# A change to a kernel

A Trainium2 kernel in raw Bass. Each change is traced through the code before it is run; then its result is given, and at the end why.

## The inputs

From the reference program:

~~~python
D_MODEL = 1024
BATCH = 1
SEQ = 1024
DEPTH = 2
DEC_BATCH = 8
DEC_SEQ = 8
PAST_LEN = 8192
PAGE_SIZE = 128
N_BRANCH = 4
D_BRANCH = D_MODEL // N_BRANCH
N_GROUPS = 4
GROUP_DIM = D_BRANCH // N_GROUPS
CONV_A_W = 3
CONV_B_W = 31
POOL_WINDOWS = (2, 4, 8, 16)
POOL_MAX = 16
CHUNK = 128
D_PLE = 256
D_FF = 2816
N_EXPERTS = 8
TOP_K = 2
D_FF_EXPERT = 3584
N_DENSE = (DEPTH + 1) // 2
N_MOE = DEPTH // 2
EPS = 1e-6
OFF_A_H = 0
OFF_A_B = OFF_A_H + D_BRANCH
OFF_A_C = OFF_A_B + D_BRANCH
OFF_CF_A = OFF_A_C + D_BRANCH
OFF_CF_B = OFF_CF_A + D_BRANCH
OFF_POOL = OFF_CF_B + D_BRANCH
OFF_U = OFF_POOL + D_BRANCH
OFF_V = OFF_U + D_BRANCH
OFF_GATE = OFF_V + D_BRANCH
IN_COLS = OFF_GATE + N_BRANCH * D_MODEL
kernel_name = 'gated_conv_pool_sgu_hybrid_step'
~~~

The reference program's inputs, by name, type and shape:

~~~text
x_prompt: float32 [1, 1024, 1024]
x_sample: float32 [8, 8, 1024]
state_conv_a: float32 [2, 8, 2, 256]
state_conv_b: float32 [2, 8, 30, 256]
state_pool: float32 [2, 8, 15, 256]
p_prompt: float32 [2, 1, 1024, 256]
p_sample: float32 [2, 8, 8, 256]
norm_mix_g: float32 [2, 1024]
w_in: float32 [2, 1024, 6144]
conv_a_w: float32 [2, 3, 256]
conv_b_w: float32 [2, 31, 256]
conv_b_bias: float32 [2, 256]
conv_b_ln_g: float32 [2, 256]
conv_b_ln_b: float32 [2, 256]
pool_w: float32 [2, 4, 64, 64]
pool_scale: float32 [2, 256]
sgu_ln_g: float32 [2, 256]
sgu_ln_b: float32 [2, 256]
sgu_w: float32 [2, 4, 128, 128]
sgu_b: float32 [2, 4, 128]
w_branch: float32 [2, 4, 256, 1024]
w_out: float32 [2, 1024, 1024]
norm_ffn_g: float32 [2, 1024]
ffn_w_gate: float32 [1, 1024, 2816]
ffn_w_up: float32 [1, 1024, 2816]
ffn_w_down: float32 [1, 2816, 1024]
router_w: float32 [1, 1024, 8]
moe_w_gate: float32 [1, 8, 1024, 3584]
moe_w_up: float32 [1, 8, 1024, 3584]
moe_w_down: float32 [1, 8, 3584, 1024]
norm_ple_g: float32 [2, 1024]
ple_w_gate: float32 [2, 1024, 1024]
ple_w_proj: float32 [2, 256, 1024]
final_norm_g: float32 [1024]
~~~

## The kernel

This version passes the check below. Parts that the changes do not touch are left out, as marked.

~~~python
from contextlib import ExitStack
import concourse.bass as bass
from concourse import mybir
F32 = mybir.dt.float32
F32R = mybir.dt.float32r
I32 = mybir.dt.int32
U32 = mybir.dt.uint32
ALU = mybir.AluOpType
ACT = mybir.ActivationFunctionType
AXX = mybir.AxisListType.X
P = 128
D = 1024
KC = D // P
DEPTH = 2
SEQ = 1024
NSEQ, DSEQ = 8, 8
NTOK = SEQ + NSEQ * DSEQ
NT = -(-NTOK // P)
DB = 256
DFF = 2816
NE = 8
DFE = 3584
EPS = 1e-6
BLOCKS = ((0, 384), (384, 384), (768, 320))
GROUPS = 4
# ... lines 26 to 39 left out
RAW, HL, BANKS, LOOK = 2, 4, 6, 3
# ... lines 41 to 43 left out
    def next(self):
        self.n += 1
        return self.sem
    def take(self, k=1):
        self.n += k
        return self.at(self.n)
    def at(self, n, mul=1, div=1):
        v = n // div * mul
        for reg, per in self.terms:
            assert per % div == 0
            v = v + reg * (per // div * mul)
        return v
    def before(self, back, mul=1):
# ... lines 57 to 66 left out
    def do(self, ins, sig=None):
        sig = sig or self.own
        ins.then_inc(sig.next(), 1)
        self.last = (sig, sig.n)
        return self.last
    def sync(self, mark=None):
        sig, n = mark or self.last
        self.eng.wait_ge(sig.sem, sig.at(n))
# ... lines 75 to 96 left out
def build(nc, A, O):
# ... lines 98 to 101 left out
    def at(name, shape, dt, off):
        return nc.alloc_sbuf_tensor_at(name, list(shape), dt, offset=off)
    def sb(name, shape, dt=F32):
        size = 4
        for s in shape[1:]:
            size *= s
        off = place[0]
        place[0] += -(-size // 32) * 32
        names[name] = off
        return at(name, shape, dt, off)
# ... lines 112 to 119 stand in the diff
    IDR = sb("IDR", [P, P], F32R)
    TRIL = sb("TRIL", [P, P])
    ONES = sb("ONES", [P, P])
    PAR = sb("PAR", [P, 4 * 38 + 7 * KC])
    RTOK = sb("RTOK", [P, NT])
    EPSC = sb("EPSC", [P, 1])
# ... lines 126 to 128 left out
    PH = place[0]
    END = nc.sbuf_usable_end
    XHF, XLF = XHI[:].bitcast(F32), XLO[:].bitcast(F32)
    MIXED = at("MIXED", [P, KC, NTOK], F32, PH)
    MLO = at("MLO", [P, KC, NTOK], F32R, PH)
    MHI = at("MHI", [P, KC, NTOK], F32R, PH + 34816)
# ... lines 135 to 146 left out
    V, SWRAW, BDRAW, WT, BD, BIAS, LNG, LNB, ST, PRS, NRS, BNS, MV, VR = sub.values()
    PA, PB, PC = 2, 30, 15
    WA, WB, WC = (p + SEQ + NSEQ * (p + DSEQ) for p in (PA, PB, PC))
    AR1 = PH + 34816
    GLU = at("GLU", [P, 2, WB], F32, AR1)
    SQB = at("SQB", [P, 2, NTOK], F32, AR1)
    up = lambda size: -(-size // 32) * 32
    YB = at("YB", [P, 2, NTOK], F32, AR1 + up(2 * WB * 4))
    AR2 = AR1 + up(2 * WB * 4) + 2 * NTOK * 4
# ... lines 156 to 158 left out
    ZP = at("ZP", [P, 2, WC], F32, AR2)
# ... lines 160 to 163 left out
    SQS = at("SQS", [P, NTOK], F32, PH + 69632)
# ... lines 165 to 174 left out
    PT = at("PT", [P, 2, NTOK], F32, PH + 34816)
# ... lines 176 to 192 left out
    YT = [mo(f"YT{i}", [P, D]) for i in range(2)]
    YT.append(at("YT2", [P, D], F32, PH + 69632))
    RW = mo("RW", [P, KC, NE])
# ... lines 196 to 200 left out
    SS = mo("SS", [P, NT, NE])
    CS = mo("CS", [P, NT, NE])
    TM = mo("TM", [P, NT, NE])
# ... lines 204 to 213 left out
    LROW = at("LROW", [1, 6, NJ], F32, lo)
# ... lines 215 to 220 stand in the diff
    assert SLOTS * NJ * 4 <= 4096 and lo + up(24 * NJ) + up(16 * SLOTS) + 4 * SLOTS <= PH + 80000 <= END - 4 * NE
    XS = nc.dram_tensor("sorted_rows", [PAIRS + CAP, D], F32).ap()
    YS = nc.dram_tensor("expert_rows", [PAIRS + CAP, D], F32).ap()
    PS = es.enter_context(nc.psum_tensor("PS", [P, 8, 512], F32))
    S = {n: sem(n) for n in (
# ... lines 226 to 232 stand in the diff
    mix_l = lambda l: [("col", l)] * 4 + [("col", l)] * 4 + [("col", l)] * 3 + [("col", l)] * 4 + [("col", l)] * 1 + [("col", l)] * 8
# ... lines 234 to 239 left out
    R_CB, R_CA, R_BIAS, R_LG, R_LB, R_PS = 0, 31, 34, 35, 36, 37
# ... lines 241 to 245 left out
        t0, n = BLOCKS[j]
# ... lines 247 to 256 left out
    def tokens(j):
        return min(P, NTOK - j * P)
# ... lines 259 to 266 left out
    Q_FFN = 3 * KC + 6 + 12 + 48 + 18 + 48 + 6 + 48 + 48 + 24
# ... lines 268 to 273 stand in the diff
        return steps[:1], steps[1:5], steps[1 + 4 * loops:]
    def spacer(eng):
        eng.sem_inc(S["spacer"], 1)
    def load_p(q, l):
        for j in range(NT):
            n = tokens(j)
            src = A["p_prompt"][l, 0, j * P:(j + 1) * P, :] if j < NT - 1 else A["p_sample"][l].rearrange("s t d -> (s t) d")
            q.dma_start(PTOK[0:n, j, :], src).then_inc(S["p_loaded"], 16)
    block = es.enter_context(nc.Block())
    @block.sync
    def _(sp):
# ... lines 285 to 304 left out
        def cols(w, c0, n=DB):
# ... lines 306 to 315 left out
        for l in range(DEPTH):
            w_in = A["w_in"][l]
            wb = A["w_branch"][l]
            def gate_project(br):
                for j in range(4):
                    load(cols(w_in, OFF_GATE + br * D + j * DB))
                    load_pw(cols(wb[br], j * DB))
                    q.n += 12
                    pw_end.append(q.at(q.n))
# ... lines 325 to 343 left out
            if l == 0:
                wg, wu, wd = (A[n][0] for n in ("ffn_w_gate", "ffn_w_up", "ffn_w_down"))
                wdr = wd.rearrange("(f p) n -> p f n", p=P)
                def step(kind, g, i=0):
                    if kind == "GU":
                        load(cols(wg, i * 512 + g * DB))
                        load(cols(wu, i * 512 + g * DB))
                    else:
                        load(wdr[:, bass.ds(i * 4 + g * 2, 2), :])
# ... lines 353 to 360 left out
                for s in tail:
# ... lines 362 to 367 stand in the diff
                wu = A["moe_w_up"][0].rearrange("e (k p) n -> p (e k) n", p=P)
# ... lines 369 to 374 left out
                        def step(kind, g, i=0):
                            if kind == "GU":
                                load(wg[:, bass.ds(e * KC, KC), bass.ds(i * 512 + g * DB, DB)])
                                load(wu[:, bass.ds(e * KC, KC), bass.ds(i * 512 + g * DB, DB)])
                            else:
                                load(wd[:, bass.ds(e * NF + i * 4 + g * 2, 2), :])
# ... lines 381 to 400 left out
    def _(g):
# ... lines 402 to 415 stand in the diff
        g.affine_select(out=IDF[:], in_=IDF[:], compare_op=ALU.not_equal, fill=1.0, base=0, pattern=[[-1, P]],
                        channel_multiplier=1).then_inc(S["consts"], 1)
        g.affine_select(out=TRIL[:], in_=TRIL[:], compare_op=ALU.is_ge, fill=0.0, base=0, pattern=[[1, P]],
# ... lines 419 to 424 stand in the diff
            for b in range(NSEQ):
                g.dma_start(BDRAW[8 * b:8 * b + 8, :, 8 * b:8 * b + 8], A["sgu_w"][l][:, 0:8, 0:8].rearrange("g t s -> t g s")
                            ).then_inc(S["sgu_loaded"], 16)
            for q in range(GROUPS):
                g.dma_start(BIAS[64 * (q % 2):64 * (q % 2) + 64, q // 2, :], A["sgu_b"][l, q, :].partition_broadcast(64)
                            ).then_inc(S["sgu_loaded"], 16)
# ... lines 431 to 450 left out
        for _ in range(24 + 4):
# ... lines 452 to 463 left out
        for _ in range(4):
# ... lines 465 to 467 left out
        for _ in range(24 + 4 - 2):
# ... lines 469 to 509 left out
        for _ in range(2):
            fold()
    @block.tensor
    def _(pe):
        unit, q, m, pw = Count(), Count(S["mm_done"]), Count(S["misc_done"]), Count()
        split = Count()
        def use(n=1):
            pe.wait_ge(S["lo_ready"], unit.at(unit.n + n))
        def open_bank():
            wait(pe, S["evicted"], q.before(BANKS - 1))
            return q.n % BANKS
        def misc_bank():
            wait(pe, S["misc_free"], m.before(1))
            if m.terms:
                spacer(pe)
            return 6 + m.n % 2
# ... lines 526 to 534 left out
        def column_unit(HI, LO, first_use=None):
            use()
            slot = unit.n % HL
            for t0, n in BLOCKS:
                b = open_bank()
# ... lines 540 to 560 stand in the diff
                    use()
                    slot = unit.n % HL
                    for t0, n in BLOCKS:
# ... lines 564 to 569 stand in the diff
                            pe.wait_ge(S[f"pw_ready{pw.n % 2}"], (pw.n // 2 + 1) * 16)
# ... lines 571 to 604 left out
        def down(hi, lo, blocks, after=lambda d: None):
# ... lines 606 to 618 left out
        for block, (t0, n) in enumerate(BLOCKS):
# ... lines 620 to 627 left out
            if block == 0:
                pe.wait_ge(S["par_loaded"], 16 * (7 + 12))
# ... lines 630 to 633 left out
                pe.transpose(PS[:, b, 152:152 + 7 * KC], NRS[:], IDF[0:7 * KC, 0:7 * KC]).then_inc(m.next(), 1)
# ... lines 635 to 653 stand in the diff
            b = misc_bank()
# ... lines 655 to 689 left out
            pe.wait_ge(S["yb_ready"], l + 1)
            for t0, n in BLOCKS:
                b = misc_bank()
                for k in range(2):
# ... lines 694 to 706 stand in the diff
            pe.wait_ge(S["pbd_loaded"], 64 * (l + 1))
            for c in range(2):
                for t0, n in BLOCKS:
# ... lines 710 to 732 stand in the diff
# ... lines 733 to 736 left out
# ... lines 737 to 765 stand in the diff
                hs.n = W_MOE
# ... lines 767 to 791 left out
                            def step(kind, g, after=lambda d: None):
                                if kind == "GU":
                                    for _ in range(4):
                                        use()
                                        b = open_bank()
                                        product(b, rows, unit.n % HL, lambda k: XSH[:, k, 0:rows], lambda k: XSL[:, k, 0:rows]).then_inc(q.next(), 1)
                                        unit.n += 1
                                else:
                                    pe.wait_ge(S["split_done"], hs.take(2))
                                    down(EHI[g % 2], ELO[g % 2], ((0, rows),), after)
# ... lines 802 to 822 left out
                for j in range(NT):
                    n = tokens(j)
                    pe.wait_ge(S["combined"], j + 1)
                    for h in range(2):
                        b = misc_bank()
                        dst = PS[:, b, 0:4 * P].rearrange("p (k t) -> p k t", k=4)[:, :, 0:n]
                        pe.matmul(dst, IDR[:], XHI[:, 4 * h:4 * h + 4, j * P:j * P + n], start=True, stop=False)
                        pe.matmul(dst, IDR[:], XLO[:, 4 * h:4 * h + 4, j * P:j * P + n], start=False, stop=False)
                        for k in range(4):
# ... lines 832 to 838 stand in the diff
                    b = misc_bank()
                    for j in range(t0 // P, -(-(t0 + n) // P)):
# ... lines 841 to 853 stand in the diff
                b = open_bank()
# ... lines 855 to 859 left out
    def _(act):
        halves, q, m = Count(S["hi_ready"]), Count(), Count()
        fold, req, split = Count(), Count(S["act_done"]), Count(S["split_hi"])
        kp = [0, kinds]
        def convert(misc=False):
            kind, norm = kp[1][kp[0] // 2]
            kp[0] += 1
            half, tile = halves.n % 2, halves.n // 2
            if norm is not None:
                if half == 0:
                    fold.n += 1
                act.wait_ge(S["folded"], fold.at(fold.n))
            else:
                act.wait_ge(S[f"raw_ready{tile % RAW}"], halves.at(halves.n, 16, 4) + 16)
            if misc:
                act.wait_ge(S["misc_done"], m.at(m.n))
            elif q.n:
                act.wait_ge(S["mm_done"], q.at(q.n))
            act.activation(WHI[halves.n % HL][:], raw_view(tile % RAW, half, kind), ACT.Copy).then_inc(halves.next(), 1)
        def serve(f):
            act.wait_ge(S["act_req"], req.at(req.n + 1))
            f().then_inc(req.next(), 1)
        def split_x(src, j, dst, t0, n, square=True):
            act.wait_ge(S["split_req"], split.at(split.n + 1))
            ins = act.activation(dst, src, ACT.Copy)
# ... lines 885 to 899 stand in the diff
                    convert()
                q.n += 3
        def states_out_act(sample, prompt, pad, lots):
            for h in range(lots + 1):
                act.wait_ge(S["stage_full"], so.take())
                n = NSEQ * pad // lots if h < lots else pad
                dst = sample.rearrange("s r c -> (s r) c")[h * n:(h + 1) * n, :] if h < lots else prompt
                act.dma_start(dst, OUTST[0:n, :]).then_inc(S["stage_out"], 16)
        so = Count()
        act.wait_ge(S["consts"], 3)
        for t0, n in BLOCKS:
# ... lines 911 to 919 left out
        for _ in range(LOOK):
            convert()
        for l in range(DEPTH):
# ... lines 923 to 948 left out
# ... lines 949 to 957 stand in the diff
            m.n += 2
# ... lines 959 to 977 stand in the diff
                            convert()
# ... lines 979 to 1006 left out
                for s in tail:
                    step(*s, last=(s == tail[-1]))
# ... lines 1009 to 1015 stand in the diff
# ... lines 1016 to 1045 left out
                            def step(kind, g, between=lambda: None):
                                if kind == "GU":
                                    for f in range(2):
                                        conv()
                                        q.n += 1
                                        serve(lambda: act.activation(EG[:, f, 0:rows], EG[:, f, 0:rows], ACT.Silu))
                                    for f in range(2):
                                        conv()
                                        q.n += 1
                                        act.wait_ge(S["split_req"], split.at(split.n + 1))
                                        act.activation(EHI[g % 2][:, f, 0:rows], T[split.n % 2][:, 0:rows], ACT.Copy).then_inc(split.next(), 1)
                                else:
                                    conv()
                                    between()
                                    q.n += KC
                                    conv()
# ... lines 1062 to 1091 left out
                for j in range(NT):
# ... lines 1093 to 1095 left out
                    for h in range(2):
                        act.wait_ge(S["misc_done"], m.at(m.n + 1))
                        act.sem_inc(S["spacer"], 1)
                        src = PS[:, 6 + m.n % 2, 0:4 * P].rearrange("p (k t) -> p k t", k=4)[:, :, 0:n]
                        act.activation(XHI[:, 4 * h:4 * h + 4, j * P:j * P + n], src, ACT.Copy)
                        if j or h:
                            act.wait_ge(S["split_done"], split.at(split.n - 1))
# ... lines 1103 to 1111 stand in the diff
                for t0, n in BLOCKS:
# ... lines 1113 to 1115 left out
                    act.activation(T[2 + split.n % 2][:, 0:n], XNEW[:, d, t0:t0 + n], ACT.Square).then_inc(split.next(), 1)
            if l == 0:
# ... lines 1118 to 1124 stand in the diff
            dst = O["y_p"][0, j * P:(j + 1) * P, :] if j < NT - 1 else O["y_s"].rearrange("s t d -> (s t) d")
            act.dma_start(dst, YOUT[j % 2][0:n, :]).then_inc(S[f"outputs{j % 2}"], 16)
        act.wait_ge(S["outputs0"], 16 * ((NT + 1) // 2))
        act.wait_ge(S["outputs1"], 16 * (NT // 2))
        act.wait_ge(S["stage_out"], 16 * 7 * DEPTH)
        act.wait_ge(S["v_out"], 32 * DEPTH)
    @block.vector
    def _(dve):
        v = Engine(dve, S["dve_own"])
        conv, q, m = Count(S["lo_ready"]), Count(S["evicted"]), Count(S["misc_free"])
        req, split = Count(S["act_req"]), Count(S["split_done"])
        sreq = Count(S["split_req"])
        kp = [0, kinds]
        def convert():
            kind, norm = kp[1][kp[0] // 2]
            kp[0] += 1
            dve.wait_ge(S["hi_ready"], conv.at(conv.n + 1))
            s = conv.n % HL
            v.do(dve.tensor_tensor(WLO[s][:], raw_view(conv.n // 2 % RAW, conv.n % 2, kind), WHI[s][:].bitcast(F32), ALU.subtract), conv)
        def main_ready():
            dve.wait_ge(S["mm_done"], q.at(q.n + 1))
            return PS[:, q.n % BANKS, :]
        def misc_ready():
            dve.wait_ge(S["misc_done"], m.at(m.n + 1))
            return PS[:, 6 + m.n % 2, :]
# ... lines 1150 to 1164 left out
        def split_x(d, j, src, low=True):
# ... lines 1166 to 1184 stand in the diff
            dve.wait_ge(S["act_done"], req.at(req.n))
        bg = [iter(())]
# ... lines 1187 to 1195 stand in the diff
                    v.do(dve.tensor_tensor(t, ps[:, 0:n], RSTD[:, t0:t0 + n], ALU.mult), q)
# ... lines 1197 to 1200 left out
                    dve.wait_ge(S["act_done"], req.at(req.n))
                    dst = MIXED[:, d, t0:t0 + n]
# ... lines 1203 to 1205 left out
                    else:
                        mk = v.do(dve.tensor_tensor(t, ps[:, 0:n], t, ALU.mult), q)
# ... lines 1208 to 1213 stand in the diff
                ps = main_ready()
# ... lines 1215 to 1264 left out
        for j, (t0, n) in enumerate(BLOCKS):
# ... lines 1266 to 1283 left out
        for _ in range(LOOK):
            convert()
        for l in range(DEPTH):
# ... lines 1287 to 1296 left out
            for c in range(2):
                convert()
# ... lines 1299 to 1305 stand in the diff
                ps = misc_ready()
                v.do(dve.tensor_scalar(V[0:n, j, :], ps[0:n, 0:DB], RTOK[0:n, j:j + 1], None, ALU.mult), m)
                v.sync()
# ... lines 1309 to 1334 stand in the diff
            ps = misc_ready()
# ... lines 1336 to 1343 left out
                         m if (c, h) == (1, 1) else None)
# ... lines 1345 to 1350 stand in the diff
                dve.wait_ge(S["act_done"], req.at(req.n))
# ... lines 1352 to 1369 left out
            dve.sem_inc(S["br_d"], 1)
# ... lines 1371 to 1416 left out
            dve.sem_inc(S["br_a"], 1)
# ... lines 1418 to 1421 left out
            dve.sem_inc(S["yb_ready"], 1)
# ... lines 1423 to 1429 left out
            dve.sem_inc(S["lnsq_ready"], 1)
# ... lines 1431 to 1448 stand in the diff
            dve.sem_inc(S["br_b"], 1)
# ... lines 1450 to 1485 left out
            dve.sem_inc(S["pooled"], 1)
            for c in range(2):
                for t0, n in BLOCKS:
                    ps = misc_ready()
# ... lines 1490 to 1503 stand in the diff
                for j, (t0, n) in enumerate(BLOCKS):
# ... lines 1505 to 1509 left out
                    v.sync()
# ... lines 1511 to 1519 stand in the diff
                def step(kind, g, last=False):
# ... lines 1521 to 1573 left out
            else:
# ... lines 1575 to 1577 left out
                v.do(dve.tensor_tensor(TRIS[:], TRIL[:], IDF[:], ALU.subtract))
# ... lines 1579 to 1586 stand in the diff
                                       RTOK[:, 0:full].unsqueeze(2).to_broadcast([P, full, NE]), ALU.mult))
# ... lines 1588 to 1614 left out
                dve.sem_inc(S["counts_ready"], 1)
# ... lines 1616 to 1630 left out
# ... lines 1631 to 1645 stand in the diff
                ACTIVE, PLACE, EXPERT, ROW, OTHER, SIZE = range(6)
                for p_ in range(EXTRA + 1):
                    dst = further(SIZE, p_) if p_ else firsts(SIZE)
# ... lines 1649 to 1688 left out
# ... lines 1689 to 1694 stand in the diff
# ... lines 1695 to 1812 left out
# ... lines 1813 to 1825 stand in the diff
# ... lines 1826 to 1844 left out
            if l == 0:
                sreq.n += KC
                dve.sem_inc(S["split_req"], KC)
        norm_tokens()
        dve.sem_inc(req.next(), 1)
        dve.wait_ge(S["act_done"], req.at(req.n))
        v.do(dve.reciprocal(RTOK[:], RTOK[:]))
        v.sync()
        dve.wait_ge(S["gain_loaded"], 16)
        for j in range(NT):
            n = tokens(j)
# ... lines 1856 to 1887 left out
~~~

## The check

Each version is built for the chip and then run in the instruction-level simulator with its race detector on. The run must end, and the outputs must be finite and agree with the reference within bounds. A version can fail by a data race, a semaphore race, a deadlock, NaN or inf, wrong values, a read of memory that it has not written, or a refusal by the build. The simulator fills memory that was never written with NaN and refuses most reads of bytes that still belong to an earlier tile.

## Change 1, to the kernel above

~~~diff
--- before.py
+++ after.py
@@ -112,8 +112,10 @@
     XHI = sb("XHI", [P, KC, NTOK], F32R)
     XLO = sb("XLO", [P, KC, NTOK], F32R)
     WRAW = [sb(f"WRAW{i}", [P, 2048]) for i in range(RAW)]
-    WHI = [sb(f"WHI{i}", [P, KC, P], F32R) for i in range(HL)]
-    WLO = [sb(f"WLO{i}", [P, KC, P], F32R) for i in range(HL)]
+    WHI_RING = sb("WHI", [P, HL, KC, P], F32R)
+    WLO_RING = sb("WLO", [P, HL, KC, P], F32R)
+    WHI = [WHI_RING[:, i] for i in range(HL)]
+    WLO = [WLO_RING[:, i] for i in range(HL)]
     RSTD = sb("RSTD", [P, NTOK])
     T = [sb(f"T{i}", [P, 384]) for i in range(4)]
     IDF = sb("IDF", [P, P])
@@ -215,6 +217,8 @@
     LSEL = at("LSEL", [1, SLOTS, NJ], F32, PH + 73984)
     LOUT = at("LOUT", [1, 4, SLOTS], F32, up(lo + 24 * NJ))
     SLI = at("SLI", [1, SLOTS], F32, lo + up(24 * NJ) + up(16 * SLOTS))
+    RWH = at("RWH", [P, KC, NE], F32R, PH + 12288 + 1024)
+    RWL = at("RWL", [P, KC, NE], F32R, PH + 12288 + 2048)
     TRIS = at("TRIS", [P, P], F32, PH + 12288)
     YG = [[at(f"YG{i}{k}", [P, D], F32, PH + 8192 * i + 4096 * k) for k in range(2)] for i in range(3)]
     TC = [at(f"TC{i}", [P, 4, P], F32, PH + 24576 + 2048 * i) for i in range(2)]
@@ -226,7 +230,7 @@
         "raw_ready0", "raw_ready1", "folded", "hi_ready", "lo_ready", "pw_ready0", "pw_ready1",
         "mm_done", "evicted", "misc_done", "misc_free", "act_req", "act_done", "split_req", "split_hi", "split_done",
         "dve_own", "act_own", "pool_own", "consts", "x_loaded0", "x_loaded1", "x_loaded2", "weighted", "gain_loaded", "par_loaded", "prs_loaded", "sgu_zeroed", "st_loaded", "sgu_loaded", "pbd_loaded", "pads_clear",
-        "rstd_ready", "sq_ready", "sgu_weights", "v_ready", "br_a", "br_b", "br_c", "br_d", "yb_ready", "lnsq_ready", "pooled",
+        "diag_ready", "sq_ready", "sgu_weights", "v_ready", "br_a", "br_b", "br_c", "br_d", "yb_ready", "lnsq_ready", "pooled",
         "stage_full", "stage_out", "outputs0", "outputs1", "tok_ready", "p_loaded", "p_ready", "mixed_ready", "rows_ready", "rows_gone0", "rows_gone1", "tri_ready",
         "counts_ready", "items_ready", "scattered", "xg_ready", "xg_used", "xs_ready", "ys_full", "ys_out", "gathered0", "gathered1", "gathered2", "gather_used", "combined",
         "xnew_ready", "y_full", "v_out", "par_ready", "rw_loaded", "phase_clear", "spacer")}
@@ -268,6 +272,7 @@
     Q_LAST_DOWN = Q_FFN + 12 + 36 * (FFN_GROUPS - 1)
     W_FFN = 3 * KC + KC + 3 * KC
     W_MIX1 = W_FFN + 6 * FFN_GROUPS + 3 * KC + 3 * KC
+    MERGE_EARLY = (AR2 + up(2 * WC * 4) - (PH + 34816)) // (NTOK * 4)
     W_MOE = W_MIX1 + KC + KC + 3 * KC
     def ffn_schedule(n, loops):
         steps = list(groups(n))
@@ -362,6 +367,7 @@
                     step(*s)
                 q.n += 36 * FFN_GROUPS
             else:
+                q.n += 2 * NT
                 sp.wait_ge(S["items_ready"], 1)
                 n_items = sp.value_load(ITEMS[0:1, L_NUM:L_NUM + 1], min_val=NE, max_val=SLOTS)
                 wg = A["moe_w_gate"][0].rearrange("e (k p) n -> p (e k) n", p=P)
@@ -402,14 +408,6 @@
         pool = Engine(g, S["pool_own"])
         tile = Count()
         kp = [0]
-        for j in range(7):
-            src = (A["norm_mix_g"][j % 2] if j < 2 else A["norm_ffn_g"][j % 2] if j < 4 else A["norm_ple_g"][j % 2] if j < 6
-                   else A["final_norm_g"])
-            g.dma_start(NRS[j * KC:(j + 1) * KC, :], src.rearrange("(k p) -> k p", p=P)).then_inc(S["par_loaded"], 16)
-        for l in range(DEPTH):
-            for r, n, src in ((R_CB, 31, A["conv_b_w"][l]), (R_CA, 3, A["conv_a_w"][l]), (R_BIAS, 1, A["conv_b_bias"][l:l + 1]),
-                              (R_LG, 1, A["conv_b_ln_g"][l:l + 1]), (R_LB, 1, A["conv_b_ln_b"][l:l + 1]), (R_PS, 1, A["pool_scale"][l:l + 1])):
-                g.dma_start(PRS[r:r + n, l, :], src).then_inc(S["par_loaded"], 16)
         g.memset(IDF[:], 0.0).then_inc(S["pool_own"], 1)
         g.memset(TRIL[:], 1.0).then_inc(S["pool_own"], 1)
         g.wait_ge(S["pool_own"], 2)
@@ -419,6 +417,14 @@
                         channel_multiplier=-1).then_inc(S["consts"], 1)
         g.iota(FIXT[:], pattern=[[0, 2], [1, 16]], base=1, channel_multiplier=0,
                allow_small_or_imprecise_dtypes=True).then_inc(S["consts"], 1)
+        for j in range(7):
+            src = (A["norm_mix_g"][j % 2] if j < 2 else A["norm_ffn_g"][j % 2] if j < 4 else A["norm_ple_g"][j % 2] if j < 6
+                   else A["final_norm_g"])
+            g.dma_start(NRS[j * KC:(j + 1) * KC, :], src.rearrange("(k p) -> k p", p=P)).then_inc(S["par_loaded"], 16)
+        for l in range(DEPTH):
+            for r, n, src in ((R_CB, 31, A["conv_b_w"][l]), (R_CA, 3, A["conv_a_w"][l]), (R_BIAS, 1, A["conv_b_bias"][l:l + 1]),
+                              (R_LG, 1, A["conv_b_ln_g"][l:l + 1]), (R_LB, 1, A["conv_b_ln_b"][l:l + 1]), (R_PS, 1, A["pool_scale"][l:l + 1])):
+                g.dma_start(PRS[r:r + n, l, :], src).then_inc(S["par_loaded"], 16)
         def layer_params(l):
             g.wait_ge(S["sgu_zeroed"], l + 1)
             g.dma_start(SWRAW[:], A["sgu_w"][l].rearrange("g t s -> t g s")).then_inc(S["sgu_loaded"], 16)
@@ -540,21 +546,23 @@
                 product(b, n, slot, lambda k: HI[:, k, t0:t0 + n], lambda k: LO[:, k, t0:t0 + n],
                         first_use if t0 == 0 else None).then_inc(q.next(), 1)
             unit.n += 1
-        def stats():
-            rs.n += 1
-            pe.wait_ge(S["sq_ready"], sq.take())
-            for t0, n in BLOCKS:
-                b = misc_bank()
-                pe.matmul(PS[:, b, 0:n], ONES[:], SQS[:, t0:t0 + n], start=True, stop=True).then_inc(m.next(), 1)
-        def rstd_tokens():
-            pe.wait_ge(S["rstd_ready"], rs.n)
+        def token_sums(*parts):
             b = misc_bank()
             for j in range(NT):
                 n = tokens(j)
-                ins = pe.matmul(PS[0:n, b, j:j + 1], RSTD[:, j * P:j * P + n], IDF[:, 0:1], start=True, stop=True)
+                for x, part in enumerate(parts):
+                    ins = pe.matmul(PS[0:n, b, j:j + 1], part[:, j * P:j * P + n], ONES[:, 0:1], start=(x == 0), stop=(x == len(parts) - 1))
             ins.then_inc(m.next(), 1)
-        sq, rs = Count(), Count()
-        def gate_project(ready, count, Y):
+        def stats():
+            pe.wait_ge(S["sq_ready"], sq.take())
+            token_sums(SQS)
+        def spread():
+            pe.wait_ge(S["diag_ready"], diag.take())
+            for j, (t0, n) in enumerate(BLOCKS):
+                b = misc_bank()
+                pe.matmul(PS[:, b, 0:n], ONES[:], T[j][:, 0:n], start=True, stop=True).then_inc(m.next(), 1)
+        sq, diag = Count(), Count()
+        def gate_project(ready, count, Y, after_first=lambda: None):
             pe_ready = [False]
             for j in range(4):
                 for h in range(2):
@@ -564,6 +572,7 @@
                         b = open_bank()
                         product(b, n, slot, lambda k: XHI[:, k, t0:t0 + n], lambda k: XLO[:, k, t0:t0 + n]).then_inc(q.next(), 1)
                         if not pe_ready[0]:
+                            after_first()
                             pe.wait_ge(S[ready], count)
                             pe_ready[0] = True
                         if h == 0 and t0 == 0:
@@ -635,19 +644,19 @@
         for l in range(DEPTH):
             stats()
             column_unit(XHI, XLO, first_use=(W_MIX1 if l else None))
+            spread()
             column_unit(XHI, XLO)
-            rstd_tokens()
             use(2)
             for j in range(NT):
                 n = tokens(j)
                 b = misc_bank()
-                for h in range(2):
-                    s = (unit.n + h) % HL
-                    for k in range(KC):
-                        xh, xl = XHI[:, k, j * P:j * P + n], XLO[:, k, j * P:j * P + n]
-                        pe.matmul(PS[0:n, b, h * P:(h + 1) * P], xh, WHI[s][:, k, :], start=(k == 0), stop=False)
-                        pe.matmul(PS[0:n, b, h * P:(h + 1) * P], xl, WHI[s][:, k, :], start=False, stop=False)
-                        ins = pe.matmul(PS[0:n, b, h * P:(h + 1) * P], xh, WLO[s][:, k, :], start=False, stop=(k == KC - 1))
+                pair = slice(unit.n % HL, unit.n % HL + 2)
+                dst = PS[0:n, b, 0:DB].rearrange("p (h c) -> p h c", h=2)
+                for k in range(KC):
+                    xh, xl = XHI[:, k, j * P:j * P + n], XLO[:, k, j * P:j * P + n]
+                    pe.matmul(dst, xh, WHI_RING[:, pair, k, :], start=(k == 0), stop=False)
+                    pe.matmul(dst, xl, WHI_RING[:, pair, k, :], start=False, stop=False)
+                    ins = pe.matmul(dst, xh, WLO_RING[:, pair, k, :], start=False, stop=(k == KC - 1))
                 ins.then_inc(m.next(), 1)
             unit.n += 2
             pe.wait_ge(S["sgu_loaded"], 16 * (1 + NSEQ + GROUPS + 2) * (l + 1))
@@ -694,13 +703,10 @@
                     ins = pe.matmul(PS[:, b, 0:n], ONES[:], YB[:, k, t0:t0 + n], start=(k == 0), stop=(k == 1))
                 ins.then_inc(m.next(), 1)
             column_unit(XHI, XLO)
+            pe.wait_ge(S["lnsq_ready"], l + 1)
+            token_sums(SQB[:, 0, :], SQB[:, 1, :])
             column_unit(XHI, XLO)
-            pe.wait_ge(S["lnsq_ready"], l + 1)
-            for t0, n in BLOCKS:
-                b = misc_bank()
-                for k in range(2):
-                    ins = pe.matmul(PS[:, b, 0:n], ONES[:], SQB[:, k, t0:t0 + n], start=(k == 0), stop=(k == 1))
-                ins.then_inc(m.next(), 1)
+            spread()
             states_out(ZP, YP, PC)
             gate_project("br_b", l + 1, YB)
             pe.wait_ge(S["pooled"], l + 1)
@@ -710,23 +716,24 @@
                     b = misc_bank()
                     pe.matmul(PS[:, b, 0:n], PBD[:, c, :], YP[:, c, t0:t0 + n], start=True, stop=True).then_inc(m.next(), 1)
             gate_project("br_c", l + 1, YP)
-            pe.wait_ge(S["mixed_ready"], l + 1)
-            for _ in range(KC):
-                column_unit(MHI, MLO)
+            for d in range(KC):
+                column_unit(MHI, MLO, first_use=(W_FFN if l == 0 else W_MOE) - 3 * KC - KC if d == 0 else None)
             stats()
             if l == 0:
                 hs = Count()
-                def step(kind, g):
+                def step(kind, g, first=False):
                     if kind == "GU":
-                        for _ in range(4):
+                        for u in range(4):
                             column_unit(XHI, XLO)
+                            if first and u == 0:
+                                spread()
                     else:
                         pe.wait_ge(S["split_done"], hs.take(2 * 3))
                         down(HHI[g % 2], HLO[g % 2], BLOCKS)
                 hs.n = W_FFN
                 head, body, tail = ffn_schedule(FFN_GROUPS, FFN_LOOP)
                 for s in head:
-                    step(*s)
+                    step(*s, first=True)
                 with pe.Fori(0, FFN_LOOP) as i:
                     cs = [unit, q, hs]
                     per = {unit: 12, q: 2 * (12 + 24), hs: 12}
@@ -737,29 +744,34 @@
                 for s in tail:
                     step(*s)
             else:
-                rstd_tokens()
                 pe.wait_ge(S["tri_ready"], 1)
                 b = misc_bank()
                 for j in range(NT):
                     n = tokens(j)
                     for k in range(KC):
-                        pe.matmul(PS[0:n, b, j * NE:(j + 1) * NE], XHF[:, k, j * P:j * P + n], RW[:, k, :], start=(k == 0), stop=False)
-                        ins = pe.matmul(PS[0:n, b, j * NE:(j + 1) * NE], XLF[:, k, j * P:j * P + n], RW[:, k, :], start=False, stop=(k == KC - 1))
+                        xh, xl, dst = XHI[:, k, j * P:j * P + n], XLO[:, k, j * P:j * P + n], PS[0:n, b, j * NE:(j + 1) * NE]
+                        pe.matmul(dst, xh, RWH[:, k, :], start=(k == 0), stop=False)
+                        pe.matmul(dst, xl, RWH[:, k, :], start=False, stop=False)
+                        ins = pe.matmul(dst, xh, RWL[:, k, :], start=False, stop=(k == KC - 1))
                 ins.then_inc(m.next(), 1)
-                pe.wait_ge(S["counts_ready"], 1)
-                b = misc_bank()
-                for j in range(NT):
-                    pe.matmul(PS[:, b, j * NE:(j + 1) * NE], TRIS[:], SS[:, j, :], start=True, stop=False)
-                    pe.matmul(PS[:, b, j * NE:(j + 1) * NE], ONES[:], CS[:, j, :], start=False, stop=True)
-                pe.matmul(PS[:, b, NT * NE:(NT + 1) * NE], ONES[:], TM[:, 0, :], start=True, stop=True).then_inc(m.next(), 1)
-                for j in range(NT):
+                def rows(j):
                     n = tokens(j)
                     for h in range(2):
-                        b = misc_bank()
+                        b = open_bank()
                         for k in range(4):
                             pe.matmul(PS[0:n, b, k * P:(k + 1) * P], XHI[:, 4 * h + k, j * P:j * P + n], IDR[:], start=True, stop=False)
                             ins = pe.matmul(PS[0:n, b, k * P:(k + 1) * P], XLO[:, 4 * h + k, j * P:j * P + n], IDR[:], start=False, stop=True)
-                        ins.then_inc(m.next(), 1)
+                        ins.then_inc(q.next(), 1)
+                for j in range(2):
+                    rows(j)
+                pe.wait_ge(S["counts_ready"], 1)
+                b = misc_bank()
+                flat = lambda t: t[:].rearrange("p j e -> p (j e)")
+                pe.matmul(PS[:, b, 0:NT * NE], TRIS[:], flat(SS), start=True, stop=False)
+                pe.matmul(PS[:, b, 0:NT * NE], ONES[:], flat(CS), start=False, stop=True)
+                pe.matmul(PS[:, b, NT * NE:(NT + 1) * NE], ONES[:], TM[:, 0, :], start=True, stop=True).then_inc(m.next(), 1)
+                for j in range(2, NT):
+                    rows(j)
                 pe.wait_ge(S["items_ready"], 1)
                 n_items = pe.value_load(ITEMS[0:1, L_NUM:L_NUM + 1], min_val=NE, max_val=SLOTS)
                 hs = Count()
@@ -832,7 +844,6 @@
                             c0 = (4 * h + k) * P
                             ins = pe.matmul(PS[:, b, k * P:k * P + n], YG[j % 3][0][0:n, c0:c0 + P], IDF[0:n, 0:n], start=False, stop=(k == 3))
                         ins.then_inc(m.next(), 1)
-            stats()
             pe.wait_ge(S["p_loaded"], 16 * NT * (l + 1))
             for c in range(2):
                 for t0, n in BLOCKS:
@@ -841,13 +852,9 @@
                         w = tokens(j)
                         ins = pe.transpose(PS[:, b, j * P - t0:j * P - t0 + w], PTOK[0:w, j, c * P:(c + 1) * P], IDF[0:w, 0:w])
                     ins.then_inc(m.next(), 1)
-            gate_project("p_ready", l + 1, PT)
-        pe.wait_ge(S["sq_ready"], sq.take())
-        b = misc_bank()
-        for j in range(NT):
-            n = tokens(j)
-            ins = pe.matmul(PS[0:n, b, j:j + 1], SQS[:, j * P:j * P + n], ONES[:, 0:1], start=True, stop=True)
-        ins.then_inc(m.next(), 1)
+            stats()
+            gate_project("p_ready", l + 1, PT, after_first=spread)
+        stats()
         for j in range(NT):
             n = tokens(j)
             for h in range(2):
@@ -885,15 +892,15 @@
             if square:
                 ins = act.activation(T[2 + split.n % 2][:, 0:n], src, ACT.Square)
             ins.then_inc(split.next(), 1)
-        def norm_sqrt():
-            serve(lambda: act.activation(RSTD[:], RSTD[:], ACT.Sqrt, bias=EPSC[:], scale=1.0 / D))
-        def sigmoid_steps(flush=0):
+        def norm_sqrt(count=D):
+            serve(lambda: act.activation(RTOK[:], RTOK[:], ACT.Sqrt, bias=EPSC[:], scale=1.0 / count))
+        def sigmoid_steps(after=lambda d: None):
             for u in range(KC):
-                if u < KC - flush:
-                    convert()
+                convert()
                 for j, (t0, n) in enumerate(BLOCKS):
                     serve(lambda: act.activation(T[req.n % 2][:, 0:n], T[req.n % 2][:, 0:n], ACT.Sigmoid))
                     q.n += 2
+                after(u)
         def plain(units, flush=0):
             for u in range(units):
                 if u < units - flush:
@@ -949,9 +956,10 @@
             plain(2)
             sigmoid_steps()
             m.n += 3
-            plain(2)
-            m.n += 3
-            serve(lambda: act.activation(SQB[:, 0, :], SQB[:, 0, :], ACT.Sqrt, bias=EPSC[:], scale=1.0 / DB))
+            plain(1)
+            norm_sqrt(DB)
+            plain(1)
+            m.n += 1 + 3
             act.wait_ge(S["act_req"], req.at(req.n + 1))
             act.activation(YB[:, 0, :], YB[:, 0, :], ACT.Silu, bias=par(l, 0, R_LB), scale=par(l, 0, R_LG))
             act.activation(YB[:, 1, :], YB[:, 1, :], ACT.Silu, bias=par(l, 1, R_LB), scale=par(l, 1, R_LG)).then_inc(req.next(), 1)
@@ -959,19 +967,22 @@
             states_out_act(O["c_s"][l], O["c_p"][l, 0], PC, 1)
             sigmoid_steps()
             m.n += 6
-            sigmoid_steps()
-            for d in range(KC):
+            def merge_high(d):
                 act.wait_ge(S["split_req"], split.at(split.n + 1))
                 act.activation(MHI[:, d, :], MIXED[:, d, :], ACT.Copy).then_inc(split.next(), 1)
+            sigmoid_steps(after=lambda d: merge_high(d) if d < MERGE_EARLY else None)
+            for d in range(MERGE_EARLY, KC):
+                merge_high(d)
             for d in range(KC):
                 if not (l == 1 and d >= KC - LOOK):
                     convert()
                 for t0, n in BLOCKS:
                     split_x(T[split.n % 2][:, 0:n], 0, XHI[:, d, t0:t0 + n], t0, n)
                 q.n += 3
-            m.n += 3
+            m.n += 1
             norm_sqrt()
             if l == 0:
+                m.n += 3
                 def step(kind, g, last=False):
                     if kind == "GU":
                         for f in range(2):
@@ -1009,7 +1020,8 @@
             else:
                 for k in range(2):
                     serve(lambda: act.activation(TW[:, k, :], TW[:, k, :], ACT.Sigmoid))
-                m.n += 1 + 2 + 2 * NT
+                m.n += 2
+                q.n += 2 * NT
                 act.wait_ge(S["items_ready"], 1)
                 n_items = act.value_load(ITEMS[0:1, L_NUM:L_NUM + 1], min_val=NE, max_val=SLOTS)
                 cs = [halves, q, m, req, split]
@@ -1103,9 +1115,9 @@
                             act.sem_inc(S["spacer"], 1)
                         act.activation(TC[h][:, :, 0:n], src, ACT.Square).then_inc(split.next(), 1)
                         m.n += 1
+            m.n += 6 + 1
+            norm_sqrt()
             m.n += 3
-            norm_sqrt()
-            m.n += 6
             for d in range(KC):
                 if not (l == 1 and d >= KC - LOOK):
                     convert()
@@ -1118,7 +1130,7 @@
                 for d in range(KC):
                     act.wait_ge(S["split_req"], split.at(split.n + 1))
                     act.activation(XHI[:, d, :], XNEW[:, d, :], ACT.Copy).then_inc(split.next(), 1)
-        serve(lambda: act.activation(RTOK[:], RTOK[:], ACT.Sqrt, bias=EPSC[:], scale=1.0 / D))
+        norm_sqrt()
         for j in range(NT):
             n = tokens(j)
             act.wait_ge(S["y_full"], j + 1)
@@ -1166,19 +1178,33 @@
             dve.sem_inc(sreq.next(), 1)
             finish_x()
             pending.append((d, j, src, sreq.n, low))
-        def norm():
-            for t0, n in BLOCKS:
-                ps = misc_ready()
-                v.do(dve.tensor_copy(RSTD[:, t0:t0 + n], ps[:, 0:n]), m)
-            request()
-            v.do(dve.reciprocal(RSTD[:], RSTD[:]), rst)
-            v.sync()
-        rst = Count(S["rstd_ready"])
         def norm_tokens():
             ps = misc_ready()
             v.do(dve.tensor_copy(RTOK[:, 0:NT - 1], ps[:, 0:NT - 1]))
             v.do(dve.tensor_copy(RTOK[0:64, NT - 1:NT], ps[0:64, NT - 1:NT]), m)
-            v.sync()
+            request()
+            v.do(dve.reciprocal(RTOK[:], RTOK[:]))
+            v.sync()
+        def diagonals():
+            for j, (t0, n) in enumerate(BLOCKS):
+                whole = n // P
+                dst = T[j][:, 0:whole * P].rearrange("p (j t) -> p j t", t=P)
+                c0 = t0 // P
+                v.do(dve.tensor_tensor(dst, IDF[:].unsqueeze(1).to_broadcast([P, whole, P]),
+                                       RTOK[:, c0:c0 + whole].unsqueeze(2).to_broadcast([P, whole, P]), ALU.mult))
+                if n % P:
+                    v.do(dve.tensor_scalar(T[j][:, whole * P:n], IDF[:, 0:n % P], RTOK[:, c0 + whole:c0 + whole + 1], None, ALU.mult))
+            v.sync()
+            dve.sem_inc(S["diag_ready"], 1)
+        def spread_rstd():
+            for t0, n in BLOCKS:
+                ps = misc_ready()
+                v.do(dve.tensor_copy(RSTD[:, t0:t0 + n], ps[:, 0:n]), m)
+            v.sync()
+        def norm():
+            norm_tokens()
+            diagonals()
+            spread_rstd()
         def request():
             v.sync()
             dve.sem_inc(req.next(), 1)
@@ -1187,9 +1213,14 @@
         def background(k):
             for _ in range(k):
                 next(bg[0], None)
-        def gate_project(br_first, br_pulls):
+        def merge_low(d):
+            dve.wait_ge(S["split_hi"], split.at(split.n + 1))
+            v.do(dve.tensor_tensor(MLO[:, d, :], MIXED[:, d, :], MHI[:, d, :].bitcast(F32), ALU.subtract), split)
+        def gate_project(br_first, br_pulls, merge=False):
             for d in range(KC):
                 convert()
+                if merge and 1 <= d <= MERGE_EARLY:
+                    merge_low(d - 1)
                 for t0, n in BLOCKS:
                     ps = main_ready()
                     t = T[req.n % 2][:, 0:n]
@@ -1208,6 +1239,8 @@
                         v.sync(mk)
                         v.do(dve.tensor_tensor(dst, dst, t, ALU.add))
                         v.sync()
+                if merge:
+                    dve.sem_inc(sreq.next(), 1)
         def padded_unit(buf, pad, c, times=False, tmp=[0]):
             convert()
             for j, (t0, n) in enumerate(BLOCKS):
@@ -1299,7 +1332,6 @@
                 for t0, n in BLOCKS:
                     ps = main_ready()
                     v.do(dve.tensor_tensor(UB[:, c, t0:t0 + n], ps[:, 0:n], RSTD[:, t0:t0 + n], ALU.mult), q)
-            norm_tokens()
             convert()
             for j in range(NT):
                 n = tokens(j)
@@ -1309,26 +1341,6 @@
                 v.do(dve.bn_stats(BNS[0:n, j, :], V[0:n, j, :]))
                 v.sync()
                 v.do(dve.bn_aggr(MV[0:n, j, :], BNS[0:n, j, :]))
-            v.sync()
-            dve.sem_inc(req.next(), 1)
-            dve.wait_ge(S["act_done"], req.at(req.n))
-            v.do(dve.reciprocal(VR[:], VR[:]))
-            v.sync()
-            for j in range(NT):
-                n = tokens(j)
-                v.do(dve.tensor_scalar(V[0:n, j, :], V[0:n, j, :], MV[0:n, j, 0:1], VR[0:n, j:j + 1], ALU.subtract, ALU.mult))
-            v.sync()
-            dve.wait_ge(S["sgu_loaded"], 16 * (1 + NSEQ + GROUPS + 2) * (l + 1))
-            for j in range(NT):
-                n = tokens(j)
-                v.do(dve.tensor_tensor(V[0:n, j, :], V[0:n, j, :], LNG[0:n, :], ALU.mult))
-            v.sync()
-            for j in range(NT):
-                n = tokens(j)
-                v.do(dve.tensor_tensor(V[0:n, j, :], V[0:n, j, :], LNB[0:n, :], ALU.add))
-            v.sync()
-            dve.sem_inc(S["v_ready"], 1)
-            convert()
             ps = misc_ready()
             v.do(dve.tensor_tensor(WT[:], ps.rearrange("p (g t) -> p g t", g=GROUPS), TRIL[:].unsqueeze(1).to_broadcast([P, GROUPS, P]),
                                    ALU.mult), m)
@@ -1345,6 +1357,26 @@
             ps = misc_ready()
             v.do(dve.tensor_copy(KEEP[:], ps[:, 0:272]), m)
             v.sync()
+            v.sync()
+            dve.sem_inc(req.next(), 1)
+            dve.wait_ge(S["act_done"], req.at(req.n))
+            v.do(dve.reciprocal(VR[:], VR[:]))
+            v.sync()
+            for j in range(NT):
+                n = tokens(j)
+                v.do(dve.tensor_scalar(V[0:n, j, :], V[0:n, j, :], MV[0:n, j, 0:1], VR[0:n, j:j + 1], ALU.subtract, ALU.mult))
+            v.sync()
+            dve.wait_ge(S["sgu_loaded"], 16 * (1 + NSEQ + GROUPS + 2) * (l + 1))
+            for j in range(NT):
+                n = tokens(j)
+                v.do(dve.tensor_tensor(V[0:n, j, :], V[0:n, j, :], LNG[0:n, :], ALU.mult))
+            v.sync()
+            for j in range(NT):
+                n = tokens(j)
+                v.do(dve.tensor_tensor(V[0:n, j, :], V[0:n, j, :], LNB[0:n, :], ALU.add))
+            v.sync()
+            dve.sem_inc(S["v_ready"], 1)
+            convert()
             for c in range(2):
                 padded_unit(GLU, PB, c)
                 dve.sem_inc(req.next(), 1)
@@ -1431,18 +1463,15 @@
             v.do(dve.memset(ZP[:, :, 0:PC], 0.0))
             for c in range(2):
                 v.do(dve.tensor_copy(pad_sample(ZP, c, PC)[:, :, 0:PC], KEEP[:, c * 120:c * 120 + 120].rearrange("p (s t) -> p s t", s=NSEQ)))
-            for c in range(2):
-                padded_unit(ZP, PC, c)
+            padded_unit(ZP, PC, 0)
+            norm_tokens()
+            diagonals()
+            padded_unit(ZP, PC, 1)
             for t0, n in BLOCKS:
                 ps = misc_ready()
-                v.do(dve.tensor_copy(SQB[:, 0, t0:t0 + n], ps[:, 0:n]), m)
-            v.sync()
-            dve.sem_inc(req.next(), 1)
-            dve.wait_ge(S["act_done"], req.at(req.n))
-            v.do(dve.reciprocal(SQB[:, 0, :], SQB[:, 0, :]))
-            v.sync()
-            for c in range(2):
-                v.do(dve.tensor_tensor(YB[:, c, :], YB[:, c, :], SQB[:, 0, :], ALU.mult))
+                for c in range(2):
+                    y = YB[:, c, t0:t0 + n]
+                    v.do(dve.tensor_tensor(y, y, ps[:, 0:n], ALU.mult), m if c else None)
             v.sync()
             dve.sem_inc(req.next(), 1)
             dve.wait_ge(S["act_done"], req.at(req.n))
@@ -1490,14 +1519,10 @@
                     v.do(dve.tensor_scalar(YP[:, c, t0:t0 + n], ps[:, 0:n], par(l, c, R_PS), None, ALU.mult), m)
             v.sync()
             dve.sem_inc(S["br_c"], 1)
-            gate_project(False, 0)
-            for d in range(KC):
-                dve.sem_inc(sreq.next(), 1)
-            for d in range(KC):
-                dve.wait_ge(S["split_hi"], sreq.at(sreq.n - KC + d + 1))
-                v.do(dve.tensor_tensor(MLO[:, d, :], MIXED[:, d, :], MHI[:, d, :].bitcast(F32), ALU.subtract), split)
-            v.sync()
-            dve.sem_inc(S["mixed_ready"], 1)
+            gate_project(False, 0, merge=True)
+            for d in range(MERGE_EARLY, KC):
+                merge_low(d)
+            v.sync()
             for d in range(KC):
                 if not (l == 1 and d >= KC - LOOK):
                     convert()
@@ -1511,9 +1536,9 @@
                     split_x(d, j, t)
             finish_x()
             dve.sem_inc(sqc.next(), 1)
-            norm()
             dve.wait_ge(S["stage_out"], 16 * stage.n)
             if l == 0:
+                norm()
                 for d in range(KC):
                     v.do(dve.tensor_tensor(ACC[:, d, :], XHF[:, d, :], XLF[:, d, :], ALU.add))
                 v.sync()
@@ -1579,8 +1604,13 @@
                 v.do(dve.memset(LG[:], 0.0))
                 dve.wait_ge(S["rw_loaded"], 16)
                 v.do(dve.tensor_tensor(RW[:], RW[:], gain(3).unsqueeze(2).to_broadcast([P, KC, NE]), ALU.mult))
+                v.sync()
+                v.do(dve.tensor_copy(RWH[:], RW[:]))
+                v.sync()
+                v.do(dve.tensor_tensor(RWL[:], RW[:], RWH[:].bitcast(F32), ALU.subtract))
+                v.sync()
+                dve.sem_inc(S["tri_ready"], 1)
                 norm_tokens()
-                dve.sem_inc(S["tri_ready"], 1)
                 ps = misc_ready()
                 full, rest = NT - 1, tokens(NT - 1)
                 v.do(dve.tensor_tensor(LG[:, 0:full, :], ps[:, 0:full * NE].rearrange("p (j e) -> p j e", e=NE),
@@ -1631,15 +1661,6 @@
                 v.sync()
                 v.do(dve.tensor_copy(POSI[:], POSF[:]))
                 v.sync()
-                for j in range(NT):
-                    n = tokens(j)
-                    if j >= 2:
-                        dve.wait_ge(S[f"rows_gone{j % 2}"], 32 * (j // 2))
-                    for h in range(2):
-                        ps = misc_ready()
-                        v.do(dve.tensor_scalar(YT[j % 2][0:n, h * 512:h * 512 + 512], ps[0:n, :], RTOK[0:n, j:j + 1], None, ALU.mult), m)
-                    v.sync()
-                    dve.sem_inc(S["rows_ready"], 1)
                 lrow = lambda r: LROW[0:1, r, :]
                 further = lambda r, p_: LROW[0:1, r, 0:NE * EXTRA].rearrange("o (e x) -> o e x", x=EXTRA)[:, :, p_ - 1]
                 firsts = lambda r: LROW[0:1, r, NE * EXTRA:NJ]
@@ -1689,6 +1710,15 @@
                 v.do(dve.tensor_copy(ITEMS[0:1, L_NUM:L_NUM + 1], LOUT[0:1, 3, 0:1]))
                 v.sync()
                 dve.sem_inc(S["items_ready"], 1)
+                for j in range(NT):
+                    n = tokens(j)
+                    if j >= 2:
+                        dve.wait_ge(S[f"rows_gone{j % 2}"], 32 * (j // 2))
+                    for h in range(2):
+                        ps = main_ready()
+                        v.do(dve.tensor_scalar(YT[j % 2][0:n, h * 512:h * 512 + 512], ps[0:n, :], RTOK[0:n, j:j + 1], None, ALU.mult), q)
+                    v.sync()
+                    dve.sem_inc(S["rows_ready"], 1)
                 n_items = dve.value_load(ITEMS[0:1, L_NUM:L_NUM + 1], min_val=NE, max_val=SLOTS)
                 cs = [conv, q, m, req, split, sreq, v.own]
                 per = {conv: 2 * len(item_kinds), q: 12 * MOE_GROUPS, m: 14, req: 2 * MOE_GROUPS, split: KC + 2 * MOE_GROUPS,
@@ -1813,13 +1843,13 @@
                 sreq.n += 2 * NT
                 dve.sem_inc(S["split_req"], 2 * NT)
                 dve.sem_inc(sqc.next(), 1)
-            norm()
             for c in range(2):
                 for t0, n in BLOCKS:
                     ps = misc_ready()
                     v.do(dve.tensor_copy(PT[:, c, t0:t0 + n], ps[:, 0:n]), m)
             v.sync()
             dve.sem_inc(S["p_ready"], 1)
+            norm()
             for d in range(KC):
                 if not (l == 1 and d >= KC - LOOK):
                     convert()
~~~

### Trace

1. Hunks in order.
- WHI/WLO become views of two rings.
- RWH and RWL are added at PH+13312 and PH+14336.
- `rstd_ready` gives way to `diag_ready`; `MERGE_EARLY` is new; SP adds `q.n += 2 * NT`.
- Pool issues the parameter DMAs after the constants.
- PE: `token_sums`, `stats` and `spread` replace the three-block sums and `rstd_tokens`. V uses paired matmuls. The layer-norm sum, merge, router and counts matmuls change; `rows` moves from banks 6-7 to banks 0-5; the PLE sum moves and the final sum becomes `stats()`.
- ACT: `norm_sqrt` acts on RTOK; `merge_high` runs inside the sigmoid steps; `m` and `q` counts shift; the final Sqrt becomes `norm_sqrt()`.
- DVE: `norm_tokens` gains a request and a reciprocal. `diagonals`, `spread_rstd` and `merge_low` are new. The V normalization, rows and PLE norm move, and `mixed_ready` is no longer incremented.

2. Rings. `pair = slice(unit.n % HL, unit.n % HL + 2)` must not wrap past 4. In layer 0, two column units precede it, so the slice is 2:4. The other counts shown add units in twos, so the start is 0 or 2 and stays inside. The moving operand is [128, 2, 128] and the output is 256 fp32 in one bank. One `start=(k == 0)` now opens both halves, which matches the PSUM rule of the Trainium skill that a start clears the whole bank for the quadrants written. No fault there.

3. `token_sums`. For each j the parts run back to back, with start on the first. The start for j=1 clears the written bits but not column 0's data, and column 0 is complete by then. `SQB[:, 0, :]` and `SQB[:, 1, :]` are guarded by `lnsq_ready`. The order is sound.

4. `diagonals`. The blocks are 384, 384 and 320 wide. For j=2, `whole` is 2 and `n % P` is 64, so T[2][:, 256:320] takes column 8 of RTOK. Does `RTOK[64:128, 8]` hold NaN? IDF is zero there, yet NaN times zero would spread through ONES. The only copy shown fills 0:64, and any initializing write is in left-out lines. The passing kernel already ran Sqrt and reciprocal over `RTOK[:]`, so such a write is plausible but not shown. If the value is finite, each product is zero.

5. Is T free? In the main norms, `finish_x()` and the squares precede the sums. PE reads T in `spread`, and DVE waits on `misc_done` in `spread_rstd` before later work. In the layer norm, `padded_unit(ZP, PC, 1)` runs between writing T and evicting the spread. Its body is left out, so whether the plain form writes T cannot be seen.

6. Misc counts. Mix: 1 sum + 3 spread against 3 + 1 before. Layer norm: `m.n += 1 + 3`, matching `token_sums` and `spread`. FFN: 1 then 3. MoE: 1, then router and counts, 2. PLE: 6 + 1, then 3. Each agrees with PE. In FFN and PLE, PE runs one product before `spread`; its weights come from the `LOOK` lead, so no cycle appears there.

7. Early merge. WB = 30+1024+304 = 1358, so GLU rounds to 10880 bytes; YB is 8704. WC = 15+1024+184 = 1223, so ZP rounds to 9792. The sum 29376 // 4352 gives MERGE_EARLY = 6, so MHI[0..5] ends at 26112, inside GLU, YB and ZP. At d=0, DVE raises `split_req` after consuming that unit's products. PE matmuls finish in order, so its reads of those buffers are over. At d=1, `merge_low(0)` waits for ACT's `merge_high(0)`, which precedes ACT's convert for step 1: the same order on both sides.

8. Can `merge_high(6)` overwrite YP early? YP's address is left out. Supposing it starts where ZP ends, MHI[6] (26112 to 30464) touches bytes 29376 to 30464, tokens 0 to 271 of c=0. Those belong to block 0. ACT reaches `merge_high(6)` after serving the third sigmoid of u=7, requested after DVE took block 0's branch product. `merge_high(7)` needs the eighth increment, after all of them. Under that placement the reads are ordered.

9. The removed `mixed_ready` wait is replaced by `first_use`: 56−32 = 24 in layer 0 and W_MIX1+8 in layer 1, the split counts at which the merges begin. The per-k wait itself is left out. No remaining wait on `mixed_ready` is printed.

10. MoE. RWH is written from RW with a sync before RWL and another before `tri_ready`, which PE awaits. TRIS takes 512 bytes at PH+12288, below RWH. `q` gains 18 on PE, SP, ACT and DVE. PE issues four row products, then the counts, then continues. DVE needs only the counts to reach `items_ready`, then evicts rows, so six banks suffice. The flat counts matmul writes 72 columns, and TM's start leaves their data intact.

11. Request pairing of `norm_tokens`. The new body holds `request()`, which increments `act_req` and waits for `act_done`, then takes the reciprocal. Each caller needs one ACT serve. Layer norm: one `norm_sqrt(DB)`. Before FFN/MoE: one. PLE: one. These pair.

12. The tail of DVE lies outside every hunk, so it stays:
`norm_tokens()`
`dve.sem_inc(req.next(), 1)`
`dve.wait_ge(S["act_done"], req.at(req.n))`
`v.do(dve.reciprocal(RTOK[:], RTOK[:]))`.
In the old body `norm_tokens` made no request, so these lines made the only one. Now, with R requests before the tail, `norm_tokens` makes R+1 and the next line makes R+2.

13. Does ACT serve twice there? Its tail has one line, `norm_sqrt()`, replacing one old `serve`; next comes `act.wait_ge(S["y_full"], j + 1)`. ACT brings `act_done` to R+1 and stops for y_full ≥ 1. DVE waits for `act_done` ≥ R+2 before it reaches the final loop over tokens, where the y rows must be formed. PE's last products cannot help, since only ACT's serves count into `act_done`. No later ACT serve is printed after that wait. DVE and ACT therefore wait on each other for ever.

14. Weighing. The final double request is met on every schedule and needs no hidden line. The layer-norm use of T and RTOK's unused rows rest on left-out code and are weaker. Even finishing both requests would take Sqrt and reciprocal twice, but the run should not get that far. The forecast is a hang at the final normalization, with DVE waiting on `act_done` and ACT on `y_full`.

Verdict before the run: it deadlocks (chance of passing: 4 in 100).

### Result

The version deadlocked.

~~~text
DeadlockException: Deadlock detected!
simulate(): machine quiescent with 6 timeline(s) still parked — deadlock:
  The program has branches, so an instruction said to be still to come may never run.
  Core 0: DVE is stuck at I-31129 (Reciprocal, kernel.py:1881): act_done (Sem112) is 549 and must be >= 550. Everything found on this core that adds to it has run; ACT I-22124 (Activation, kernel.py:896) is the last in program order.
  Core 0: PL is stuck at I-31245 (EventSemaphore, just after kernel.py:454): barrier_Pool_Activation_PE_DVE_SP_gather (Sem96) is 1 and must be >= 4. ACT I-31236 (Drain) would add 1, but comes 12 instructions after I-22126, where ACT is stuck; 2 more instructions would add to it.
  Core 0: PE is stuck at I-18823 (EventSemaphore, just before kernel.py:864): evicted (Sem108) is 2394 and must be >= 2395. DVE I-31137 (TensorScalarPtr, kernel.py:1890) would add 1, but comes 4 instructions after I-31129, where DVE is stuck; 17 more instructions would add to it.
  Core 0: ACT is stuck at I-22126 (DMACopy, kernel.py:1138): y_full (Sem169) is 0 and must be >= 1. DVE I-31143 (EventSemaphore, just before kernel.py:1890) would add 1, but comes 7 instructions after I-31129, where DVE is stuck; 8 more instructions would add to it.
  Core 0: SP is stuck at I-31243 (EventSemaphore, just after kernel.py:308): barrier_Pool_Activation_PE_DVE_SP_release (Sem97) is 0 and must be >= 1. PL I-31246 (EventSemaphore) would add 4, but comes 1 instruction after I-31245, where PL is stuck.
~~~

## Trying a fix

Steps 12 and 13 found it: DVE's Reciprocal needs `act_done` 550 while ACT's serves end at 549 and ACT waits on `y_full`. A repair must leave one request, Sqrt and reciprocal in the tail; the helper already supplies them, so the old tail copy goes.

~~~diff
--- before.py
+++ after.py
@@ -1877,8 +1877,4 @@
                 dve.sem_inc(S["split_req"], KC)
         norm_tokens()
-        dve.sem_inc(req.next(), 1)
-        dve.wait_ge(S["act_done"], req.at(req.n))
-        v.do(dve.reciprocal(RTOK[:], RTOK[:]))
-        v.sync()
         dve.wait_ge(S["gain_loaded"], 16)
         for j in range(NT):
~~~

The tail then makes one request, met by ACT's final `norm_sqrt()`, and `norm_tokens` ends with the reciprocal and a `v.sync()`, so the y rows follow. DVE reached the tail, so the earlier counts let the run through. The values were not yet compared: a left-out use of T between `diagonals` and `spread` could still fail. These risks are modest. Chance of passing: 83 in 100.

The patched version passed the check.

The pass confirms that one request, Sqrt and reciprocal in the tail suffice. `norm_tokens` supplies the request and the reciprocal, and ACT's final `norm_sqrt()` supplies the Sqrt, so "the helper already supplies them" is exact only for the first and the last; the patched version was not run on a chip. The patch cures the fault and gives up no overlap and no part of the change. The forecast's NaN and T risks rested on left-out lines, and the simulator's run met neither. The reordered hunks were not tested alone.

## Why change 1 failed

The rule comes from the code: each request that DVE counts into a wait on `act_done` needs one ACT serve. Before the change `norm_tokens` made no request, so the tail's own `dve.sem_inc(req.next(), 1)` was the only one and met ACT's single final `serve`. The change put a request into the helper and left the tail's own in place, which ended that pairing. A chip would likely hang too, since the Trainium skill's page on debugging hangs lists unsatisfiable semaphore waits as a cause (not run).

The trace in hindsight. The forecast was right, and by the real cause. Steps 12 and 13 decided it and hold; the message's 549 and 550 are their R+1 and R+2, so R is 548. Step 6 is wrong in a detail: in the FFN a whole `column_unit`, three products, precedes `spread`, and only in the PLE is it one product. Step 7's "the same order on both sides" is also inexact: DVE runs `convert()` before `merge_low(d - 1)`, while ACT runs `merge_high(0)` before its `convert()` for step 1. No cycle follows, since `split_req` was already raised at the end of d=0. Steps 4, 5 and 8 rested on left-out lines: RTOK's unused rows, whether `padded_unit` writes T, and YP's address. Step 9 left the per-k wait unseen. The patched version keeps all of these, so its pass settles those doubts for the simulator and not for the chip.

To carry over. When a request and its wait are moved into a shared helper, go through every caller, those outside the diff included, remove a caller's own copy of that request, and count the requests against the serves on the other engine.
